# A change to a kernel

A Trainium2 kernel in raw Bass. Each change is traced through the code before it is run; then its result is given, and at the end why.

## The inputs

From the reference program:

~~~python
D_MODEL = 1024
BATCH = 1
SEQ = 512
DEPTH = 2
HEAD_DIM = 64
N_GROUPS = 4
GROUP_WIDTH = D_MODEL // N_GROUPS
D_MIX = N_GROUPS * GROUP_WIDTH
A_Q_HEADS = GROUP_WIDTH // HEAD_DIM
A_KV_HEADS = 2
D_Q_HEADS = GROUP_WIDTH // HEAD_DIM
D_KV_HEADS = 2
B_HEADS = GROUP_WIDTH // HEAD_DIM
C_HEADS = GROUP_WIDTH // HEAD_DIM
CONV_WIDTH = 3
WINDOW = 128
BLOCK = 128
GRID_W = 64
AXIS_DIM = HEAD_DIM // 2
ROPE_THETA = 10000.0
D_FF = 4 * D_MODEL
LN_EPS = 1e-5
RMS_EPS = 1e-6
DN_ALPHA = (2 * DEPTH) ** 0.25
DN_BETA = (8 * DEPTH) ** -0.25
NEG_INF = -1e30
SPLIT_SIZES = (
    A_Q_HEADS * HEAD_DIM, A_KV_HEADS * HEAD_DIM, A_KV_HEADS * HEAD_DIM,
    GROUP_WIDTH, GROUP_WIDTH, GROUP_WIDTH,
    GROUP_WIDTH,
    D_Q_HEADS * HEAD_DIM, D_KV_HEADS * HEAD_DIM, D_KV_HEADS * HEAD_DIM,
)
D_IN_PROJ = 2048
kernel_name = 'hymba_style_hybrid_encoder'
_drawn_inputs = setup_inputs
def setup_inputs(seed: int = 0) -> dict:
    key = jax.random.key(seed)
    ks = jax.random.split(key, 16)
    f32 = jnp.float32
    nrm = lambda k, shape: jax.random.normal(k, shape, dtype=f32)
    return {
        'x': nrm(ks[0], (BATCH, SEQ, D_MODEL)),
        'ln_in_g': 1.0 + 0.02 * nrm(ks[1], (D_MODEL,)),
        'ln_in_b': 0.02 * nrm(ks[2], (D_MODEL,)),
        'w_in': nrm(ks[3], (DEPTH, D_MODEL, D_IN_PROJ)) * D_MODEL ** -0.5,
        'conv_w': nrm(ks[4], (DEPTH, CONV_WIDTH, GROUP_WIDTH)) * CONV_WIDTH ** -0.5,
        'sink': 0.5 * nrm(ks[5], (DEPTH, A_Q_HEADS)),
        'qn_g': 1.0 + 0.02 * nrm(ks[6], (DEPTH, HEAD_DIM)),
        'kn_g': 1.0 + 0.02 * nrm(ks[7], (DEPTH, HEAD_DIM)),
        'grp_g': 1.0 + 0.02 * nrm(ks[8], (DEPTH, D_MIX)),
        'w_out': nrm(ks[9], (DEPTH, D_MIX, D_MODEL)) * (D_MIX ** -0.5) * DN_BETA,
        'ln1_g': 1.0 + 0.02 * nrm(ks[10], (DEPTH, D_MODEL)),
        'ln1_b': 0.02 * nrm(ks[11], (DEPTH, D_MODEL)),
        'w1': nrm(ks[12], (DEPTH, D_MODEL, D_FF)) * (D_MODEL ** -0.5) * DN_BETA,
        'w2': nrm(ks[13], (DEPTH, D_FF, D_MODEL)) * (D_FF ** -0.5) * DN_BETA,
        'ln2_g': 1.0 + 0.02 * nrm(ks[14], (DEPTH, D_MODEL)),
        'ln2_b': 0.02 * nrm(ks[15], (DEPTH, D_MODEL)),
    }
def setup_inputs(seed=0):
    import zlib
    import numpy as np
    out = dict(_drawn_inputs(seed))
    spreads = {}
    factors = {'sink': 8.0, 'qn_g': 8.0, 'kn_g': 8.0, 'grp_g': 5.751}
    for name, (base, spread) in spreads.items():
        noise = np.random.default_rng([zlib.crc32(name.encode()), seed]).standard_normal(out[name].shape)
        drawn = base * np.exp(spread * noise) if base else spread * noise
        out[name] = __import__('jax').numpy.asarray(drawn.astype(out[name].dtype))
    for name, factor in factors.items():
        out[name] = (out[name] * factor).astype(out[name].dtype)
    return out
~~~

## The kernel

This version passes the check below. Parts that the changes do not touch are left out, as marked.

~~~python
import math
from contextlib import ExitStack
import numpy as np
import concourse.bass as bass
from concourse import mybir
F32 = mybir.dt.float32
F32R = mybir.dt.float32r
ALU = mybir.AluOpType
ACT = mybir.ActivationFunctionType
AX_X = mybir.AxisListType.X
P = 128
D_MODEL = 1024
SEQ = 512
DEPTH = 2
HEAD_DIM = 64
GROUP = 256
# ... lines 17 to 26 left out
KT = D_MODEL // P
BANK = 512
BLOCK = 2048
RAW = 2
RING = 4
# ... lines 32 to 51 left out
QK = GROUP + P
QK_HEADS = QK // HEAD_DIM
UNITS = 32
# ... lines 55 to 57 left out
PER_LAYER = dict(
# ... lines 59 to 63 left out
    rope_cos=TOK, rope_sin=2 * TOK, qk_roped=2 * TOK, tk_copied=2 * TOK, aq_hi=4, aq_lo=4, bu_copied=2,
    conv_step=8, conv_out=2, group_square=4, square_added=2, square_sum=2,
# ... lines 66 to 72 stand in the diff
    return 2 * kv + j
def gain_column(b, j):
    return COL_GRP + 2 + j if b == IN_BLOCKS + 1 else COL_HEADS + 2 * (b - IN_BLOCKS - 2) + j
def unit(u):
    qb, j, kv = (u % 16) // 4, (u // 2) % 2, u % 2
    if u >= 16:
        return True, j, kv, qb, 0, TOK
    return False, j, kv, qb, max(0, qb - 1), min(TOK, qb + 2)
STAGES = 4
PAIRS = UNITS // 2
EARLY = 3
def pair(p):
# ... lines 85 to 92 stand in the diff
for _g in range(3):
    SIDE_STEPS.update({4 * _g + _t: w_items(_g, _t, _t + 1) for _t in range(TOK)})
# ... lines 95 to 100 left out
def sides_of(step):
    return range(FIRST_OF[step], FIRST_OF[step] + len(SIDE_STEPS[step])) if step in SIDE_STEPS else ()
# ... lines 103 to 108 left out
def build(nc, x_in, w_in, cols_in, rows_in, qk_gain_in, rope_in, dist_in, dft_in, head_dft_in, ident_first_in, out):
    ctx = ExitStack()
    with ctx:
        sems = {}
# ... lines 113 to 117 left out
        def place(name, shape, dt=F32, at=None):
            size = 4 * math.prod(shape[1:])
            offset = top[0] if at is None else at
            t = nc.alloc_sbuf_tensor_at(name, list(shape), dt, offset=offset)
            if at is None:
                top[0] += (size + 31) // 32 * 32
                assert top[0] <= nc.sbuf_usable_end, (name, top[0])
            return t, offset
        x, _ = place("x", [P, TOK, D_MODEL])
        h_hi, at_hi = place("h_hi", [P, KT, SEQ], F32R)
        h_lo, at_lo = place("h_lo", [P, KT, SEQ], F32R)
        mix_hi, _ = place("mix_hi", [P, KT, SEQ], F32R, at=at_hi)
        mix_lo, _ = place("mix_lo", [P, KT, SEQ], F32R, at=at_lo)
        w_raw, _ = place("w_raw", [P, RAW, BLOCK])
        w_hi, _ = place("w_hi", [P, RING, BLOCK], F32R)
        w_lo, _ = place("w_lo", [P, RING, BLOCK], F32R)
        hid_hi, at_hid = place("hid_hi", [P, HALF_KT, 7, HALF_TOK], F32R)
        hid_lo, _ = place("hid_lo", [P, HALF_KT, 7, HALF_TOK], F32R)
# ... lines 136 to 142 left out
        tk = share("tk", [P, TOK, GROUP + P])
        qkr = share("qkr", [P, TOK, QK])
        dv = share("dv", [P, TOK, P])
        dq_odd = share("dq_odd", [P, 2, SEQ], F32R)
        ak_twice, _ = place("ak_twice", [P, TOK, GROUP], at=rest[0])
        dq = share("dq", [P, 2, SEQ])
        dq_lo, _ = place("dq_lo", [P, 2, SEQ], F32R, at=rest[0] - 4 * 2 * SEQ)
        dk_twice, _ = place("dk_twice", [P, TOK, GROUP], at=rest[0])
        dk_lo = share("dk_lo", [P, 2, SEQ], F32R)
        pT = share("pT", [P, 2, BANK])
        y, at_y = place("y", [P, 2, SEQ])
        at_bz = rest[0] + 4 * (STAGES - 1) * BANK
        bz, _ = place("bz", [P, 2, SEQ], F32, at=at_bz)
        stage = share("stage", [P, STAGES, BANK])
        rest[0] = at_bz + 4 * 2 * SEQ
        head_out, _ = place("head_out", [P, 2, GROUP], F32, at=at_bz + 4 * SEQ)
        at_bo = rest[0]
        bo = share("bo", [P, 2, SEQ])
        dq_even, _ = place("dq_even", [P, 2, SEQ], F32R, at=at_bo)
        dk_hi, _ = place("dk_hi", [P, 2, SEQ], F32R, at=at_hid + 4 * TOK * (GROUP + P))
        co, _ = place("co", [P, 2, SEQ], F32, at=at_lo + 4 * 4 * SEQ)
        ak_hi, _ = place("ak_hi", [P, 2, SEQ], F32R, at=at_hi + 4 * 6 * SEQ)
        ak_lo, _ = place("ak_lo", [P, 2, SEQ], F32R, at=at_lo + 4 * 6 * SEQ)
        sqg, _ = place("sqg", [P, 2, SEQ], F32, at=at_y)
        at_sqd = rest[0]
        sqd = share("sqd", [P, 2, QK])
        rope_a = share("rope_a", [P, QK])
# ... lines 170 to 175 stand in the diff
        hid_sum, _ = place("hid_sum", [P, 4, HALF_TOK], F32, at=at_rows)
        qk_gain, _ = place("qk_gain", [P, QK])
        cols, _ = place("cols", [P, N_COLS])
        folded = share("folded", [P, TOK, GROUP])
        dist = share("dist", [P, 3 * P])
        dft, _ = place("dft", [P, TOK // 2, SEQ], F32, at=at_third)
        rope, _ = place("rope", [P, 2, TOK, HEAD_DIM], F32, at=at_third + 4 * (TOK // 2) * SEQ)
        head_dft, _ = place("head_dft", [P, 2, P], F32, at=at_third + 4 * ((TOK // 2) * SEQ + 2 * TOK * HEAD_DIM))
        ident_first, _ = place("ident_first", [P, P + 2 * KT])
        ident, first = ident_first[:, 0:P], ident_first[:, P:P + 2 * KT]
        ones, _ = place("ones", [P, 1])
        half_neg, _ = place("half_neg", [P, TOK * QK_HEADS])
        bn, _ = place("bn", [P, TOK, 2, 6])
        moments, _ = place("moments", [P, TOK, 2])
        row_sum, _ = place("row_sum", [P, 5])
        neg_mean, _ = place("neg_mean", [P, 5])
        row_square, _ = place("row_square", [P, 5])
        var_eps, _ = place("var_eps", [P, TOK])
        rstd, _ = place("rstd", [P, TOK])
        qk_ss, _ = place("qk_ss", [P, TOK, QK_HEADS])
        qk_r, _ = place("qk_r", [P, TOK, QK_HEADS])
        mean_sq, _ = place("mean_sq", [P, 4, TOK])
        group_r, _ = place("group_r", [P, 4, TOK])
        mx, _ = place("mx", [P, 2])
        neg_mx, _ = place("neg_mx", [P, 2])
        p_sum, _ = place("p_sum", [P, 2, 4])
# ... lines 202 to 208 stand in the diff
        w_half_landed = [sem(f"w_half_landed{b}") for b in range(RAW)]
        first_kept = sem("first_kept")
# ... lines 211 to 223 left out
        def twice(heads):
            return heads.rearrange("p (h d) -> p h d", h=2).unsqueeze(2).to_broadcast([P, 2, 2, HEAD_DIM])
        def at_(l, name, n):
            return l * PER_LAYER[name] + n
        def wait(eng, l, name, n):
            eng.wait_ge(sems[name], at_(l, name, n))
        def turn_bank(which, t, half):
            return bank[2 * t + half if which else 4 + half]
        def first_row(which, half):
            return bank[(2, 6)[which] + half]
# ... lines 234 to 241 stand in the diff
            return l * PER_LAYER["w_lo"] + c * CHUNK_OPERANDS + (MLP0 + i)
        def raw_of(i):
# ... lines 244 to 248 left out
        def _(sp):
            def load_weights(b, half):
                c = slice(half * BLOCK // 2, (half + 1) * BLOCK // 2)
# ... lines 252 to 254 left out
            for n in range(2):
                c = slice(n * BANK, (n + 1) * BANK)
# ... lines 257 to 325 left out
        def _(pe):
# ... lines 327 to 370 left out
            for l in range(DEPTH):
# ... lines 372 to 388 left out
                def weights_low(t, kts):
                    for kt in kts:
# ... lines 391 to 393 left out
                        done = pe.matmul(dst, t_hi, m_lo, start=False, stop=kt == KT - 1)
# ... lines 395 to 466 left out
                def scores(u):
                    in_d, j, kv, qb, k0, k1 = unit(u)
# ... lines 469 to 474 left out
                    if u >= 2:
                        wait(pe, l, "probs", u - 1)
# ... lines 477 to 480 left out
                    pe.matmul(dst, both, (dk_lo if in_d else ak_lo)[:, kv, k], start=False, stop=True).then_inc(sems["scores"], 1)
# ... lines 482 to 497 left out
                def side(k):
# ... lines 499 to 502 left out
                    else:
                        before = SIDE[k - 2][0]
                        if before == "s":
                            wait(pe, l, "square_mean", kind_before(k - 2, "s") + 1)
# ... lines 507 to 514 left out
                    elif item[0] == "w":
# ... lines 516 to 518 left out
                        if g == 0:
                            wait(pe, l, "mix_lo", 2)
                        elif g == 1:
                            wait(pe, l, "fourier_lo", 2)
                        else:
                            wait(pe, l, "mix_lo", 2 + 4 * (g - 2) + t + 1)
                        for j in range(2):
                            c = 2 * g + j
                            last = three(b[:], mix_hi[:, c, t * P:(t + 1) * P], mix_lo[:, c, t * P:(t + 1) * P],
                                         *w_cols(IN_BLOCKS + g, j, D_MODEL, n * BANK, BANK), j == 0, j == 1)
                        last.then_inc(sems["products"], 1)
                def turn_stream(t):
                    name, n = {1: ("prob_copied", UNITS), 2: ("mix_lo", 10), 3: ("added", 32)}[t]
# ... lines 532 to 534 left out
                for ct in range(2):
                    wait(pe, l, "freq_copied", ct + 1)
                    done = 0
                    for which, n, at in ((0, HALF // 2 + 1, 0), (1, HALF // 2 - 1, HALF + 1), (0, HALF // 2, 1), (1, HALF // 2, HALF)):
                        last = pe.matmul(bank[4 + ct][:, at:at + 2 * n - 1:2], head_dft[:, which, :],
                                         freq[:, ct, done:done + n], start=True, stop=True)
# ... lines 541 to 552 stand in the diff
                    if u >= 2:
                        wait(pe, l, "prob_copied", u - 1)
# ... lines 555 to 600 stand in the diff
                def hidden(m, kt, t0, t1, first, last):
                    s_hi, s_lo = w_cols(m // 2, kt, 2 * P, (m % 2) * P, P)
                    c = slice(t0 * P, t1 * P)
# ... lines 604 to 612 left out
                def half_product(a, b, dst, t, kt, first):
                    q = slice(t * P, (t + 1) * P)
# ... lines 615 to 619 left out
                    done = pe.matmul(bank[dst + t][:], s_lo, m_hi, start=False, stop=stop, skip_group_check=goes_on)
                    if kt == HALF_KT - 1:
                        done.then_inc(sems["products"], 1)
# ... lines 623 to 680 left out
        def _(act):
            act.dma_start(ident_first[:], ident_first_in).then_inc(ident_landed, 16)
            def split_part(l, b, part, raw=None):
                c = slice(part * PART, (part + 1) * PART)
                done = act.copy(w_hi[:, b % RING, c], (w_raw[:, b % RAW, :] if raw is None else raw)[:, c])
# ... lines 686 to 697 left out
            def stream_high(l, which, t, half):
                wait(act, l, "turned", 8 * which + 2 * t + half + 1)
                src, dst = turned_half(which, t, half)
# ... lines 701 to 738 left out
            with act.Fori(0, DEPTH) as l:
# ... lines 740 to 744 left out
                for t in range(TOK):
# ... lines 746 to 749 left out
                    act.copy(dv[:, t, :], bank[t][:, QK:BANK]).then_inc(sems["dv_copied"], 1)
                split(l, 4, 4)
                split(l, 5, 4)
                for t in range(TOK):
                    wait(act, l, "products", 4 + t + 1)
                    act.copy(tk[:, t, :], bank[4 + t][:, 0:GROUP + P]).then_inc(sems["tk_copied"], 1)
                    act.copy(ak_twice[:, t, :].rearrange("p (h c d) -> p h c d", h=2, c=2),
                             twice(bank[4 + t][:, GROUP + P:BANK])).then_inc(sems["tk_copied"], 1)
                split(l, 6, 8)
                split(l, 7, 8)
                for j in range(2):
                    wait(act, l, "products", 8 + j + 1)
                    for kv in range(2):
                        own = slice(kv * HEAD_DIM, (kv + 1) * HEAD_DIM)
                        act.activation(aq[own, kv, j, :], bank[j][own, :], ACT.Copy, scale=HEAD_DIM ** -0.5).then_inc(sems["aq_hi"], 1)
                split(l, 8, 10)
                for j in range(2):
                    wait(act, l, "products", 10 + j + 1)
                    act.copy(bz[:, j, :], bank[2 + j][:]).then_inc(sems["bu_copied"], 1)
# ... lines 769 to 772 left out
                def square(j, src):
                    act.activation(sqg[:, j, :], src, ACT.Square).then_inc(sems["group_square"], 1)
                def mix_high(g, j, src):
                    c = 2 * g + j
                    act.activation(mix_hi[:, c, :], src, ACT.Copy, scale=cols[:, COL_GRP + c:COL_GRP + c + 1]).then_inc(sems["mix_hi"], 1)
                def exponents(u):
                    in_d, j, kv, qb, k0, k1 = unit(u)
# ... lines 780 to 783 left out
                    if in_d:
                        wait(act, l, "prob_turned", u - STAGES + 1)
                        act.activation(stage[:, u % STAGES, 0:n], bank[u % 2][:, 0:n], ACT.Exp, bias=bias,
                                       scale=HEAD_DIM ** -0.5, accum_out=p_sum[:, quad, i:i + 1]).then_inc(sems["probs"], 1)
                    else:
# ... lines 789 to 791 left out
                        act.activation(stage[:, u % STAGES, 0:n], stage[:, u % STAGES, 0:n], ACT.Exp, bias=bias,
                                       accum_out=p_sum[:, quad, i:i + 1]).then_inc(sems["probs"], 1)
                wait(act, l, "conv_out", 1)
                square(0, bo[:, 0, :])
                for kv in range(2):
                    wait(act, l, "qk_turned", kv + 1)
                    act.copy(ak_hi[:, kv, :], bank[2 + kv][:]).then_inc(sems["k_hi"], 1)
                wait(act, l, "conv_out", 2)
                square(1, bo[:, 1, :])
                for j in range(2):
                    wait(act, l, "qk_turned", 2 + j + 1)
                    act.copy(dq[:, j, :], bank[j][:]).then_inc(sems["dq_copied"], 1)
                def copy_frequencies(ct):
                    wait(act, l, "freq", ct + 1)
                    wait(act, l, "qk_roped", 2 * TOK)
                    act.copy(freq[:, ct, :], bank[4 + ct][:]).then_inc(sems["freq_copied"], 1)
# ... lines 808 to 814 left out
                for kv in range(2):
                    act.copy(dk_hi[:, kv, :], bank[6 + kv][:]).then_inc(sems["k_hi"], 1)
                exponents(1)
# ... lines 818 to 832 stand in the diff
                        act.wait_ge(w_landed[b % RAW], l * (16 * LANDED[b % RAW]) + 16 * (b // RAW + 1))
                        wait(act, l, "products", released)
                    c = slice(half * BLOCK // 2, (half + 1) * BLOCK // 2)
                    done = act.copy(w_hi[:, b % RING, c], w_raw[:, b % RAW, c])
                    if half == 1:
                        done.then_inc(sems["w_hi"], 1)
                def copy_turned(u):
                    _, _, _, _, k0, k1 = unit(u)
                    wait(act, l, "prob_turned", u + 1)
                    if u >= 2:
                        wait(act, l, "attended", u - 1)
                    act.copy(pT[:, u % 2, 0:(k1 - k0) * P], bank[2 + u % 2][:, 0:(k1 - k0) * P]).then_inc(sems["prob_copied"], 1)
                def stream_high_tile(t):
# ... lines 846 to 853 stand in the diff
                    if p in (0, 1):
                        wait(act, l, "fourier_out", p + 1)
# ... lines 856 to 863 stand in the diff
                        j = p // 2 - 1
                        wait(act, l, "mix_lo", 2)
                        wait(act, l, "dq_copied", j + 1)
                        act.copy(dq_even[:, j, :], dq[:, j, :]).then_inc(sems["dq_hi"], 1)
                        act.copy(dq_odd[:, j, :], dq[:, j, :]).then_inc(sems["dq_hi"], 1)
# ... lines 869 to 871 left out
                        split_half(12, p - 6, 24)
# ... lines 873 to 881 stand in the diff
                    if i:
                        wait(act, l, "row_square", i)
                    wait(act, l, "added", n_added)
                    act.activation(junk, x[:, t, :], ACT.Copy, accum_out=row_sum[:, i:i + 1]).then_inc(sems["row_sum"], 1)
                    wait(act, l, "row_sum", i + 1)
                    act.activation(neg_mean[:, i:i + 1], row_sum[:, i:i + 1], ACT.Copy, scale=-1.0 / D_MODEL).then_inc(sems["neg_mean"], 1)
# ... lines 888 to 895 stand in the diff
                stream_high_tile(2)
                stream_high_tile(3)
                def chunk(c, last):
                    def squared(m):
# ... lines 900 to 908 left out
                        act.activation(y[:, m % 2, :], y[:, m % 2, :], ACT.Square).then_inc(sems["hidden_square"], 1)
                        act.wait_ge(sems["hidden_square"], l * 32 + c * KT + (m + 1))
                    def first_quarter(i):
                        act.copy(hid_hi[:, i, A11, :], y[:, 0, 0:HALF_TOK]).then_inc(sems["hidden_hi"], 1)
                    def other_quarters(i):
                        act.copy(hid_hi[:, i, A12:A22 + 1, :], y[:, 1, :].rearrange("p (a n) -> p a n", a=2)).then_inc(sems["hidden_hi"], 1)
                    def sums(i):
                        act.wait_ge(sems["hidden_sum"], l * (16 * CHUNKS) + c * 16 + 4 * (i + 1))
                        act.copy(hid_hi[:, i, S1:S4 + 1, :], hid_sum[:]).then_inc(sems["hidden_hi"], 1)
# ... lines 918 to 942 left out
                def spread_rows(which):
                    for half in range(2):
                        c = slice(which * D_MODEL + half * BANK, which * D_MODEL + (half + 1) * BANK)
                        act.copy(bank[2 * which + half][:], rows[:, c]).then_inc(rows_spread, 1)
                with act.If(l > DEPTH - 2):
                    act.wait_ge(sems["rows"], 16 * 2 * DEPTH)
# ... lines 949 to 974 left out
        def _(dve):
# ... lines 976 to 1063 left out
            def low_half(l, which, t, half):
                wait(dve, l, "h_hi", 8 * which + 2 * t + half + 1)
                src, dst = turned_half(which, t, half)
# ... lines 1067 to 1110 left out
            with dve.Fori(0, DEPTH) as l:
# ... lines 1112 to 1129 left out
                for t in range(TOK):
                    heads = qkr[:, t, :].rearrange("p (h d) -> p h d", h=QK_HEADS)
                    dve.tensor_tensor(heads, heads, qk_r[:, t, :].unsqueeze(2).to_broadcast([P, QK_HEADS, HEAD_DIM]),
                                      ALU.mult).then_inc(sems["qk_unit"], 1)
                for t in range(TOK):
# ... lines 1135 to 1138 left out
                    dve.tensor_tensor(rope_a[:].rearrange("p (h d) -> p h d", h=QK_HEADS), heads,
                                      rope[:, 0:1, t, :].to_broadcast([P, QK_HEADS, HEAD_DIM]), ALU.mult).then_inc(sems["rope_cos"], 1)
# ... lines 1141 to 1143 left out
                    for f in range(2):
                        sines = rope[:, 1, t, :].rearrange("p (a f m) -> p a f m", a=2, f=2)[:, :, f, :]
                        for_heads = sines.unsqueeze(1).to_broadcast([P, QK_HEADS, 2, m])
                        src = quarters[:, :, 1 - f, :].rearrange("p (h a) m -> p h a m", a=2)
                        dst = turned[:, :, f, :].rearrange("p (h a) m -> p h a m", a=2)
                        dve.tensor_tensor(dst, src, for_heads, ALU.mult).then_inc(sems["rope_sin"], 1)
                    wait(dve, l, "rope_cos", t + 1)
                    wait(dve, l, "rope_sin", 2 * t + 2)
                    dve.tensor_tensor(qkr[:, t, 0:GROUP], rope_a[:, 0:GROUP], rope_b[:, 0:GROUP], ALU.add).then_inc(sems["qk_roped"], 1)
                    dve.tensor_tensor(dk_twice[:, t, :].rearrange("p (h c d) -> p h c d", h=2, c=2),
                                      twice(rope_a[:, GROUP:QK]), twice(rope_b[:, GROUP:QK]), ALU.add).then_inc(sems["qk_roped"], 1)
# ... lines 1155 to 1170 left out
                for j in range(2):
# ... lines 1172 to 1175 left out
                    dve.tensor_tensor(z, bank[4 + j][:], z, ALU.mult).then_inc(sems["conv_step"], 1)
                    wait(dve, l, "conv_step", 4 * j + 1)
                    dve.tensor_scalar(o, z, tap[1], None, ALU.mult).then_inc(sems["conv_step"], 1)
                    wait(dve, l, "conv_step", 4 * j + 2)
                    dve.scalar_tensor_tensor(out=o[:, 1:SEQ], in0=z[:, 0:SEQ - 1], scalar=tap[0], in1=o[:, 1:SEQ],
                                             op0=ALU.mult, op1=ALU.add).then_inc(sems["conv_step"], 1)
                    wait(dve, l, "conv_step", 4 * j + 3)
                    dve.scalar_tensor_tensor(out=o[:, 0:SEQ - 1], in0=z[:, 1:SEQ], scalar=tap[2], in1=o[:, 0:SEQ - 1],
                                             op0=ALU.mult, op1=ALU.add).then_inc(sems["conv_step"], 1)
                split_gained_half(l, 10, 0)
                split_gained_half(l, 10, 1)
                for j in range(2):
                    wait(dve, l, "products", 14 + j + 1)
                    wait(dve, l, "conv_step", 4 * j + 4)
                    dve.tensor_tensor(bo[:, j, :], bank[6 + j][:], bo[:, j, :], ALU.mult).then_inc(sems["conv_out"], 1)
                for kv in range(2):
                    wait(dve, l, "k_hi", kv + 1)
                    dve.tensor_tensor(ak_lo[:, kv, :], bank[2 + kv][:], ak_hi[:, kv, :].bitcast(F32), ALU.subtract)\
                       .then_inc(sems["k_lo"], 1)
                def mix_low(g, j, src):
                    c = 2 * g + j
                    wait(dve, l, "mix_hi", c + 1)
                    dve.scalar_tensor_tensor(out=mix_lo[:, c, :], in0=src, scalar=cols[:, COL_GRP + c:COL_GRP + c + 1],
# ... lines 1199 to 1228 stand in the diff
                    n = (k1 - k0) * P
                    sl = slice(u % 2, u % 2 + 1)
                    wait(dve, l, "scores", u + 1)
                    if u >= 2:
                        wait(dve, l, "probs", u - 1)
                    if not in_d:
                        head = head_of(j, kv)
                        if u >= STAGES:
                            wait(dve, l, "prob_turned", u - STAGES + 1)
                        d0 = (k0 - qb + 1) * P
                        dve.scalar_tensor_tensor(out=stage[:, u % STAGES, 0:n], in0=dist[:, d0:d0 + n], scalar=2.0 ** (-8.0 * (head + 1) / A_HEADS),
                                                 in1=bank[u % 2][:, 0:n], op0=ALU.mult, op1=ALU.add).then_inc(sems["biased"], 1)
# ... lines 1241 to 1243 left out
                        dve.tensor_scalar(neg_mx[:, sl], mx[:, sl], cols[:, COL_SINK + head:COL_SINK + head + 1], -1.0,
                                          ALU.max, ALU.mult).then_inc(sems["neg_max"], 1)
                    else:
                        dve.reduce_max(mx[:, sl], bank[u % 2][:, 0:n], AX_X).then_inc(sems["row_max"], 1)
                        wait(dve, l, "row_max", u + 1)
                        dve.tensor_scalar(neg_mx[:, sl], mx[:, sl], -HEAD_DIM ** -0.5, None, ALU.mult).then_inc(sems["neg_max"], 1)
# ... lines 1250 to 1253 left out
                def side(k):
# ... lines 1255 to 1260 left out
                    elif item[0] == "w":
# ... lines 1262 to 1268 left out
                        dve.scalar_tensor_tensor(out=xs, in0=b[:], scalar=group_r[:, g, t:t + 1], in1=xs, op0=ALU.mult, op1=ALU.add)\
# ... lines 1270 to 1276 left out
                for kv in range(2):
                    wait(dve, l, "k_hi", 2 + kv + 1)
                    dve.tensor_tensor(dk_lo[:, kv, :], bank[6 + kv][:], dk_hi[:, kv, :].bitcast(F32), ALU.subtract)\
                       .then_inc(sems["k_lo"], 1)
                side(0)
                for ct in range(2):
                    wait(dve, l, "sine_copied", ct + 1)
                    cosine, o = bank[4 + ct], co[:, ct, :]
                    dve.tensor_tensor(o[:, 1:HALF - 1], cosine[:, 1:HALF - 1], sine[:, ct, :], ALU.subtract).then_inc(sems["fourier_step"], 1)
# ... lines 1286 to 1291 stand in the diff
                        if u % 2 == 0:
                            for k in sides_of(p):
                                if SIDE[k][0] == "s":
                                    side(k)
# ... lines 1296 to 1317 stand in the diff
                k = 2 * l + 1
                variance_of_squares(l, 0, 2)
# ... lines 1320 to 1327 left out
                def chunk(c, last):
# ... lines 1329 to 1336 left out
                    def other_quarters(i):
# ... lines 1338 to 1350 left out
                        dve.tensor_tensor(hid_lo[:, i, A12:A22 + 1, :], y[:, 1, :].rearrange("p (a n) -> p a n", a=2),
                                          hid_hi[:, i, A12:A22 + 1, :].bitcast(F32), ALU.subtract).then_inc(sems["hidden_lo"], 1)
                        hidden_high(3 * i + 3)
                        dve.tensor_tensor(hid_lo[:, i, S1:S4 + 1, :], hid_sum[:], hid_hi[:, i, S1:S4 + 1, :].bitcast(F32),
                                          ALU.subtract).then_inc(sems["hidden_lo"], 1)
                    def add(n):
# ... lines 1357 to 1360 left out
                        dve.wait_ge(sems["added"], l * PER_LAYER["added"] + c * CHUNK_ADDS + (32 if before is None else 32 + before + t + 1))
# ... lines 1362 to 1459 left out
        def _(pool):
            def load_params(l):
                pool.dma_start(cols[:], cols_in[bass.ds(l, 1)].rearrange("a p n -> p (a n)")).then_inc(sems["param"], 16)
                pool.dma_start(qk_gain[:], qk_gain_in[bass.ds(l, 1)].to_broadcast([P, QK])).then_inc(sems["param"], 16)
            def load_rows(k):
                pool.wait_ge(sems["normed"], 8 * k)
                pool.dma_start(rows[:], rows_in[bass.ds(k - 1, 1)].to_broadcast([P, 2 * D_MODEL])).then_inc(sems["rows"], 16)
# ... lines 1467 to 1472 left out
            def split_low(l, b):
                wait(pool, l, "w_hi", b + 1)
                pool.tensor_tensor(w_lo[:, b % RING, :], w_raw[:, b % RAW, :], w_hi[:, b % RING, :].bitcast(F32),
                                   ALU.subtract).then_inc(sems["w_lo"], 1)
            def split_low_part(l, b, part):
# ... lines 1478 to 1482 left out
                c = slice(part * PART, (part + 1) * PART)
                pool.tensor_tensor(w_lo[:, b % RING, c], w_raw[:, b % RAW, c], w_hi[:, b % RING, c].bitcast(F32),
                                   ALU.subtract).then_inc(sems["w_lo" if last else "w_lo_part"], 1)
# ... lines 1486 to 1495 left out
            split_low_part(0, 1, 2)
# ... lines 1497 to 1503 stand in the diff
                for g in range(2):
                    wait(pool, l, "group_square", 2 * g + 2)
                    pool.tensor_tensor(sqg[:, 0, :], sqg[:, 0, :], sqg[:, 1, :], ALU.add).then_inc(sems["square_added"], 1)
                    if g == 1:
                        for j in range(2):
                            wait(pool, l, "mix_hi", 2 + j + 1)
                            pool.tensor_tensor(mix_lo[:, 2 + j, :], co[:, j, :], mix_hi[:, 2 + j, :].bitcast(F32), ALU.subtract)\
# ... lines 1511 to 1516 stand in the diff
                        layer_norm_rstd(2 * l + 1, q - 5, q - 4)
                    if q == 0:
                        for j in range(2):
# ... lines 1520 to 1525 stand in the diff
                        pool.dma_start(dq_even[HEAD_DIM:P, :, :], dq_lo[0:HEAD_DIM, :, :]).then_inc(sems["dq_moved"], 16)
                        pool.dma_start(dq_odd[0:HEAD_DIM, :, :], dq_lo[HEAD_DIM:P, :, :]).then_inc(sems["dq_moved"], 16)
                    if q == 2:
                        wait(pool, l, "w_lo", 12)
# ... lines 1530 to 1534 left out
                layer_norm_rstd(2 * l + 1, 2)
# ... lines 1536 to 1542 stand in the diff
                pool.wait_ge(last_scaled, 2 * t + half + 1)
                c = slice(half * BANK, (half + 1) * BANK)
                pool.tensor_tensor(x[:, t, c], x[:, t, c], rows[:, D_MODEL + half * BANK:D_MODEL + (half + 1) * BANK],
                                   ALU.add).then_inc(last_normed, 1)
            layer_norm_rstd(2 * DEPTH, 0, 2)
# ... lines 1548 to 1550 left out
            layer_norm_rstd(2 * DEPTH, 2, 3)
            add_offset(2, 0)
            add_offset(2, 1)
            layer_norm_rstd(2 * DEPTH, 3)
# ... lines 1555 to 1636 left out
~~~

## The check

Each version is built for the chip and then run in the instruction-level simulator with its race detector on. The run must end, and the outputs must be finite and agree with the reference within bounds. A version can fail by a data race, a semaphore race, a deadlock, NaN or inf, wrong values, a read of memory that it has not written, or a refusal by the build. The simulator fills memory that was never written with NaN and refuses most reads of bytes that still belong to an earlier tile.

## Change 1, to the kernel above

~~~diff
--- before.py
+++ after.py
@@ -66,7 +66,7 @@
     mix_hi=12, mix_lo=10, fourier_lo=2, square_mean=10, group_rstd=10,
     qk_turned=6, k_hi=4, k_lo=4, dq_copied=2, dq_hi=4, dq_lo=2, dq_moved=32, freq=2, freq_copied=2, mixed=2, sine_copied=2, folded=2, fourier_step=4, fourier_out=2,
     scores=UNITS, biased=16, row_max=UNITS, neg_max=UNITS, sink_exp=16, probs=UNITS, denom=4,
-    inv_denom=8, head_out=8, out_square=8, mix_turned=8, prob_turned=UNITS, prob_copied=UNITS, attended=UNITS,
+    inv_denom=8, inv_widened=8, inv_turned=8, inv_copied=8, head_out=8, out_square=8, out_square_added=8, quad_sum=8, prob_turned=UNITS, prob_copied=UNITS, attended=UNITS,
     added=4 * 8 + CHUNKS * CHUNK_ADDS, relu=32, hidden_square=32, hidden_sum=16 * CHUNKS, hidden_hi=12 * CHUNKS, hidden_lo=12 * CHUNKS,
 )
 def head_of(j, kv):
@@ -85,8 +85,12 @@
     return [u for u in (2 * p, 2 * p + 1) if 0 <= u < UNITS]
 def quad_scaled_in(step):
     return (step - 3) // 2 if step >= 3 and step % 2 else None
-def quad_turned_in(step):
+def quad_inverted_in(step):
+    return quad_scaled_in(step + 1)
+def quad_high_in(step):
     return quad_scaled_in(step - 1)
+def quad_mean_in(step):
+    return quad_scaled_in(step - 2)
 def w_items(g, t0=0, t1=TOK):
     return [("w", g, t, n) for t in range(t0, t1) for n in range(2)]
 SIDE_STEPS = {-1: [("s", 0)]}
@@ -170,6 +174,8 @@
         rope_b = share("rope_b", [P, QK])
         freq, _ = place("freq", [P, 2, BANK], F32, at=at_sqd)
         head_square, _ = place("head_square", [P, GROUP], F32, at=at_sqd)
+        inv_rows, _ = place("inv_rows", [P, GROUP], F32, at=at_sqd + 4 * GROUP)
+        inv_wide, _ = place("inv_wide", [P, GROUP], F32, at=at_sqd + 4 * 2 * GROUP)
         sine, _ = place("sine", [P, 2, SEQ - HALF], F32, at=at_sqd + 4 * 2 * BANK)
         rows, at_rows = place("rows", [P, 2 * D_MODEL])
         aq, _ = place("aq", [P, 2, 2, SEQ], F32R, at=at_rows)
@@ -202,7 +208,6 @@
         sink_e, _ = place("sink_e", [P, 2, 4])
         den, _ = place("den", [P, 2, 4])
         inv, _ = place("inv", [P, 2, 4])
-        head_ss, _ = place("head_ss", [P, 2])
         bank = [ctx.enter_context(nc.psum_tensor(f"bank{i}", [P, BANK], F32)) for i in range(8)]
         x_landed = [sem(f"x_landed{t}") for t in range(TOK)]
         x_half_landed = [sem(f"x_half_landed{n}") for n in range(2)]
@@ -234,8 +239,8 @@
         def turned_half(which, t, half):
             place_in_h = (slice(None), slice(4 * half, 4 * half + 4), slice(t * P, (t + 1) * P))
             return turn_bank(which, t, half)[:].rearrange("p (c n) -> p c n", c=4), place_in_h
-        def turned_quad(q):
-            src = bank[4 + q % 2][:, GROUP:].rearrange("p (c n) -> p c n", c=2)
+        def quad_out(q):
+            src = head_out[:, q % 2, :].rearrange("p (c n) -> p c n", c=2)
             g, t = 2 + q // 4, q % 4
             return src, (slice(None), slice(2 * g, 2 * g + 2), slice(t * P, (t + 1) * P))
         def operand(l, c, i):
@@ -541,12 +546,15 @@
                         done += n
                     last.then_inc(sems["mixed"], 1)
                 side(0)
-                def turn_quad(q):
-                    wait(pe, l, "head_out", q + 1)
+                def turn_inverse(q):
+                    wait(pe, l, "inv_widened", q + 1)
                     for j in range(2):
-                        last = pe.transpose(bank[4 + q % 2][:, GROUP + j * P:GROUP + (j + 1) * P],
-                                            head_out[:, q % 2, j * P:(j + 1) * P], ident)
-                    last.then_inc(sems["mix_turned"], 1)
+                        last = pe.transpose(bank[4 + q % 2][:, GROUP + j * P:GROUP + (j + 1) * P], inv_wide[:, j * P:(j + 1) * P], ident)
+                    last.then_inc(sems["inv_turned"], 1)
+                def sum_quad(q):
+                    wait(pe, l, "out_square_added", q + 1)
+                    pe.matmul(bank[4 + q % 2][:, GROUP:GROUP + 1], head_square[:, 0:P], ones[:], start=True, stop=True)\
+                      .then_inc(sems["quad_sum"], 1)
                 def turn_probs(u):
                     _, _, _, _, k0, k1 = unit(u)
                     wait(pe, l, "probs", u + 1)
@@ -555,46 +563,48 @@
                     for i in range(k1 - k0):
                         last = pe.transpose(bank[2 + u % 2][:, i * P:(i + 1) * P], stage[:, u % STAGES, i * P:(i + 1) * P], ident)
                     last.then_inc(sems["prob_turned"], 1)
-                def take_values(u):
-                    in_d, j, kv, qb, k0, k1 = unit(u)
-                    wait(pe, l, "prob_copied", u + 1)
-                    if u == 0:
+                def take_values(p):
+                    in_d, j, _, _, k0, k1 = unit(2 * p)
+                    wait(pe, l, "prob_copied", 2 * p + 2)
+                    if p == 0:
                         wait(pe, l, "fourier_out", 2)
-                    if u % 4 == 0 and u >= 8:
-                        wait(pe, l, "mix_lo", 2 + u // 4 - 1)
-                    c = (2 * j + kv) * HEAD_DIM
+                    if p % 2 == 0 and p >= 4:
+                        wait(pe, l, "square_mean", 2 + p // 2 - 1)
                     for i in range(k1 - k0):
-                        v = dv[:, k0 + i, kv * HEAD_DIM:(kv + 1) * HEAD_DIM] if in_d else \
-                            tk[:, k0 + i, 2 * P + kv * HEAD_DIM:2 * P + (kv + 1) * HEAD_DIM]
-                        last = pe.matmul(bank[4 + (u // 4) % 2][:, c:c + HEAD_DIM], pT[:, u % 2, i * P:(i + 1) * P], v,
-                                         start=(i == 0), stop=(i == k1 - k0 - 1))
-                    last.then_inc(sems["attended"], 1)
+                        for kv in range(2):
+                            d = slice(kv * HEAD_DIM, (kv + 1) * HEAD_DIM)
+                            v = dv[:, k0 + i, d] if in_d else tk[:, k0 + i, 2 * P + kv * HEAD_DIM:2 * P + (kv + 1) * HEAD_DIM]
+                            done = pe.matmul(bank[4 + (p // 2) % 2][d, j * P:(j + 1) * P], v, pT[:, kv, i * P:(i + 1) * P],
+                                             start=(i == 0), stop=(i == k1 - k0 - 1))
+                            if i == k1 - k0 - 1:
+                                done.then_inc(sems["attended"], 1)
                 for p in range(PAIRS):
                     for u in pair(p):
                         if u >= 2:
                             scores(u)
                     for k in sides_of(p):
                         side(k)
-                    for u in pair(p - 2):
-                        take_values(u)
-                    if quad_turned_in(p) is not None:
-                        turn_quad(quad_turned_in(p))
+                    if p >= 2:
+                        take_values(p - 2)
+                    if quad_scaled_in(p) is not None:
+                        turn_inverse(quad_scaled_in(p))
+                    if quad_high_in(p) is not None:
+                        sum_quad(quad_high_in(p))
                     for u in pair(p - 1):
                         turn_probs(u)
                 wait(pe, l, "probs", UNITS)
                 turn_half(l, 1, 0, 0)
-                for u in pair(PAIRS - 2):
-                    take_values(u)
+                take_values(PAIRS - 2)
                 for u in pair(PAIRS - 1):
                     turn_probs(u)
-                turn_quad(6)
+                sum_quad(6)
                 turn_half(l, 1, 0, 1)
-                for u in pair(PAIRS - 1):
-                    take_values(u)
+                take_values(PAIRS - 1)
+                turn_inverse(7)
                 last_sides = list(sides_of(PAIRS))
                 side(last_sides[0])
-                turn_quad(7)
                 side(last_sides[1])
+                sum_quad(7)
                 turn_stream(1)
                 side(last_sides[2])
                 side(last_sides[3])
@@ -818,15 +828,18 @@
                 for ct in range(2):
                     wait(act, l, "mixed", ct + 1)
                     act.copy(sine[:, ct, :], bank[4 + ct][:, HALF:SEQ]).then_inc(sems["sine_copied"], 1)
+                def copy_inverse(q):
+                    wait(act, l, "inv_turned", q + 1)
+                    if q >= 1:
+                        wait(act, l, "head_out", q)
+                    act.copy(inv_rows[:], bank[4 + q % 2][:, GROUP:]).then_inc(sems["inv_copied"], 1)
                 def square_head_out(q):
                     wait(act, l, "head_out", q + 1)
                     if q >= 1:
-                        wait(act, l, "out_square", q)
-                    act.activation(head_square[:], head_out[:, q % 2, :], ACT.Square,
-                                   accum_out=head_ss[:, q % 2:q % 2 + 1]).then_inc(sems["out_square"], 1)
+                        wait(act, l, "quad_sum", q)
+                    act.activation(head_square[:], head_out[:, q % 2, :], ACT.Square).then_inc(sems["out_square"], 1)
                 def mix_high_quad(q):
-                    wait(act, l, "mix_turned", q + 1)
-                    src, dst = turned_quad(q)
+                    src, dst = quad_out(q)
                     act.copy(mix_hi[dst], src).then_inc(sems["mix_hi"], 1)
                 def split_half(b, half, released):
                     if half == 0:
@@ -846,8 +859,8 @@
                     stream_high(l, 1, t, 0)
                     stream_high(l, 1, t, 1)
                 for p in range(PAIRS):
-                    if quad_turned_in(p) is not None:
-                        square_head_out(quad_turned_in(p))
+                    if quad_high_in(p) is not None:
+                        square_head_out(quad_high_in(p))
                     for u in pair(p):
                         if u >= 2:
                             exponents(u)
@@ -856,8 +869,10 @@
                         wait(act, l, "square_sum", 1)
                         square(p, co[:, p, :])
                         act.copy(mix_hi[:, 2 + p, :], co[:, p, :]).then_inc(sems["mix_hi"], 1)
-                    if quad_turned_in(p) is not None:
-                        mix_high_quad(quad_turned_in(p))
+                    if quad_high_in(p) is not None:
+                        mix_high_quad(quad_high_in(p))
+                    if quad_scaled_in(p) is not None:
+                        copy_inverse(quad_scaled_in(p))
                     for u in pair(p - 1):
                         copy_turned(u)
                     if p in (2, 4):
@@ -873,9 +888,10 @@
                     if p in (9, 10):
                         split_half(13, p - 9, 32)
                 square_head_out(6)
+                mix_high_quad(6)
                 for u in pair(PAIRS - 1):
                     copy_turned(u)
-                mix_high_quad(6)
+                copy_inverse(7)
                 stream_high_tile(0)
                 def row_moments(i, t, n_added):
                     junk = y[:].rearrange("p a n -> p (a n)")
@@ -888,8 +904,9 @@
                     wait(act, l, "neg_mean", i + 1)
                     act.activation(junk, x[:, t, :], ACT.Square, bias=neg_mean[:, i:i + 1], accum_out=row_square[:, i:i + 1])\
                        .then_inc(sems["row_square"], 1)
+                wait(act, l, "head_out", 8)
+                mix_high_quad(7)
                 square_head_out(7)
-                mix_high_quad(7)
                 stream_high_tile(1)
                 row_moments(0, 2, 30)
                 row_moments(1, 3, 32)
@@ -1199,30 +1216,33 @@
                                              in1=mix_hi[:, c, :].bitcast(F32), op0=ALU.mult, op1=ALU.subtract).then_inc(sems["mix_lo"], 1)
                 def mean_square(dst, src, done):
                     dve.tensor_scalar(dst, src, ALPHA ** 2 / GROUP, ALPHA ** 2 * RMS_EPS, ALU.mult, ALU.add).then_inc(sems["square_mean"], 1)
-                def scale_quad(q):
+                def invert_quad(q):
                     b = q % 2
-                    wait(dve, l, "attended", 4 * q + 4)
+                    wait(dve, l, "probs", 4 * q + 4)
+                    if q >= 2:
+                        wait(dve, l, "inv_widened", q - 1)
                     total = p_sum[:, b, :]
                     if q < 4:
                         dve.tensor_tensor(den[:, b, :], p_sum[:, b, :], sink_e[:, b, :], ALU.add).then_inc(sems["denom"], 1)
                         wait(dve, l, "denom", q + 1)
                         total = den[:, b, :]
                     dve.reciprocal(inv[:, b, :], total).then_inc(sems["inv_denom"], 1)
-                    wait(dve, l, "inv_denom", q + 1)
+                def scale_quad(q):
+                    b = q % 2
+                    wait(dve, l, "attended", 4 * q + 4)
+                    wait(dve, l, "inv_copied", q + 1)
                     if q >= 2:
                         wait(dve, l, "out_square", q - 1)
-                        wait(dve, l, "mix_turned", q - 1)
-                    dve.tensor_tensor(head_out[:, b, :].rearrange("p (h d) -> p h d", h=4),
-                                      bank[4 + b][:, 0:GROUP].rearrange("p (h d) -> p h d", h=4),
-                                      inv[:, b, :].unsqueeze(2).to_broadcast([P, 4, HEAD_DIM]), ALU.mult).then_inc(sems["head_out"], 1)
+                    dve.tensor_tensor(head_out[:, b, :], bank[4 + b][:, 0:GROUP], inv_rows[:], ALU.mult).then_inc(sems["head_out"], 1)
+                def mean_quad(q):
+                    g, t = 2 + q // 4, q % 4
+                    wait(dve, l, "quad_sum", q + 1)
+                    mean_square(mean_sq[:, g, t:t + 1], bank[4 + q % 2][:, GROUP:GROUP + 1], q)
                 def mix_low_quad(q):
-                    g, t = 2 + q // 4, q % 4
-                    wait(dve, l, "out_square", q + 1)
                     if q == 0:
                         wait(dve, l, "fourier_lo", 2)
-                    mean_square(mean_sq[:, g, t:t + 1], head_ss[:, q % 2:q % 2 + 1], q)
                     wait(dve, l, "mix_hi", 4 + q + 1)
-                    src, dst = turned_quad(q)
+                    src, dst = quad_out(q)
                     dve.tensor_tensor(mix_lo[dst], src, mix_hi[dst].bitcast(F32), ALU.subtract).then_inc(sems["mix_lo"], 1)
                 def row_maximum(u):
                     in_d, j, kv, qb, k0, k1 = unit(u)
@@ -1286,6 +1306,8 @@
                     dve.tensor_tensor(o[:, SEQ - 1:HALF - 1:-1], cosine[:, 1:HALF - 1], sine[:, ct, :], ALU.add).then_inc(sems["fourier_step"], 1)
                     dve.tensor_copy(o[:, 0:HALF:HALF - 1], cosine[:, 0:HALF:HALF - 1]).then_inc(sems["fourier_out"], 1)
                 for p in range(PAIRS):
+                    if quad_mean_in(p) is not None:
+                        mean_quad(quad_mean_in(p))
                     for u in pair(p):
                         if u >= 2:
                             row_maximum(u)
@@ -1296,22 +1318,27 @@
                     for k in sides_of(p):
                         if SIDE[k][0] == "w":
                             side(k)
-                    if quad_turned_in(p) is not None:
-                        mix_low_quad(quad_turned_in(p))
+                    if quad_high_in(p) is not None:
+                        mix_low_quad(quad_high_in(p))
+                    if quad_inverted_in(p) is not None:
+                        invert_quad(quad_inverted_in(p))
                     if quad_scaled_in(p) is not None:
                         scale_quad(quad_scaled_in(p))
                     if p in (4, 6):
                         split_gained_half(l, 11, (p - 4) // 2)
                     if p == 14:
                         normalise_first(l, 0)
+                invert_quad(7)
+                mix_low_quad(6)
                 normalise_first(l, 1)
-                mix_low_quad(6)
+                mean_quad(6)
                 scale_quad(7)
                 stream_low(l, 1, 0)
                 last_sides = list(sides_of(PAIRS))
                 side(last_sides[0])
                 mix_low_quad(7)
                 side(last_sides[1])
+                mean_quad(7)
                 stream_low(l, 1, 1)
                 side(last_sides[2])
                 side(last_sides[3])
@@ -1497,7 +1524,7 @@
             split_low_part(0, 1, 3)
             load_params(0)
             layer_norm_rstd(0, 3)
-            with pool.Fori(0, DEPTH) as l:
+            for l in range(DEPTH):
                 wait(pool, l, "qk_eps", TOK)
                 power(qk_r[:].rearrange("p t h -> p (t h)"), qk_ss[:].rearrange("p t h -> p (t h)"), TOK * QK_HEADS)\
                     .then_inc(sems["qk_rstd"], 1)
@@ -1511,6 +1538,13 @@
                                 .then_inc(sems["fourier_lo"], 1)
                     wait(pool, l, "square_mean", g + 1)
                     power(group_r[:, g, :], mean_sq[:, g, :], TOK).then_inc(sems["group_rstd"], 1)
+                def widen_inverse(q):
+                    wait(pool, l, "inv_denom", q + 1)
+                    if q >= 1:
+                        wait(pool, l, "inv_turned", q)
+                    pool.tensor_copy(inv_wide[:].rearrange("p (h d) -> p h d", h=4),
+                                     inv[:, q % 2, :].unsqueeze(2).to_broadcast([P, 4, HEAD_DIM])).then_inc(sems["inv_widened"], 1)
+                widen_inverse(0)
                 for q in range(8):
                     g, t = q // 4, q % 4
                     if q in (5, 6):
@@ -1520,6 +1554,11 @@
                             wait(pool, l, "dq_hi", 2 * j + 2)
                             pool.tensor_tensor(dq_lo[:, j, :], dq[:, j, :], dq_even[:, j, :].bitcast(F32), ALU.subtract).then_inc(sems["dq_lo"], 1)
                         wait(pool, l, "dq_lo", 2)
+                    wait(pool, l, "out_square", q + 1)
+                    pool.tensor_tensor(head_square[:, 0:P], head_square[:, 0:P], head_square[:, P:GROUP], ALU.add)\
+                        .then_inc(sems["out_square_added"], 1)
+                    if q < 7:
+                        widen_inverse(q + 1)
                     wait(pool, l, "square_mean", 2 + q + 1)
                     power(group_r[:, 2 + g, t:t + 1], mean_sq[:, 2 + g, t:t + 1], 1).then_inc(sems["group_rstd"], 1)
                     if q == 0:
@@ -1536,7 +1575,7 @@
                 load_params(l + 1)
                 wait(pool, l, "hidden_lo", 12 * CHUNKS)
                 load_rows(2 * l + 2)
-                with pool.If(l < DEPTH - 1):
+                if l < DEPTH - 1:
                     layer_norm_rstd(2 * l + 2)
             pool.wait_ge(sems["rows"], 16 * 2 * DEPTH)
             def add_offset(t, half):
~~~

### Trace

Step 1. The hunks in order, with what each touches.
- `PER_LAYER`: `mix_turned` goes. `inv_widened`, `inv_turned`, `inv_copied`, `out_square_added` and `quad_sum` come, 8 each.
- Schedule helpers: `quad_turned_in` becomes `quad_inverted_in`, `quad_high_in` and `quad_mean_in`.
- SBUF: `inv_rows` and `inv_wide` at `at_sqd` plus 1024 and 2048 bytes; `head_ss` is removed.
- `turned_quad` (PSUM) becomes `quad_out` (`head_out` in SBUF).
- PE: `turn_quad` becomes `turn_inverse` and `sum_quad`, both in columns from `GROUP` of `bank[4 + q % 2]`. `take_values` works by pair with V stationary. The step order and tail change.
- ACT: `copy_inverse` is new; `square_head_out` loses its accumulator; the order and tail change.
- DVE: `scale_quad` splits into `invert_quad` and `scale_quad`, and `mean_quad` comes out of `mix_low_quad`; the order changes.
- Pool: the layer loop becomes a Python loop, with `widen_inverse` and an add on `head_square`.

Step 2. Helpers. `quad_scaled_in` gives quad 0 at step 3, quad 1 at step 5, quad 6 at step 15. So quad q is inverted at step 2q+2, scaled at 2q+3, high at 2q+4 and averaged at 2q+5. For quad 0 these are 2, 3, 4 and 5. Quad 7, and the later parts of quad 6, sit in the tails.

Step 3. Does the overlay of `inv_rows` and `inv_wide` clobber live data? `sqd` is 2·384·4 = 3072 bytes, and `inv_wide` ends at exactly 3072. Both lie under `freq` (4096 bytes), which PE reads for `mixed`. Pool's first write waits `inv_denom` 1. DVE issues that inside its pair loop, after `wait(dve, l, "sine_copied", ct + 1)`, and ACT made that copy after `mixed`. The `freq` reads therefore precede it. ACT itself waited for `mixed` before it writes `inv_rows`. The overlay is ordered.

Step 4. Is the new layout right? Pair p has j = p % 2 and quad p//2. The matmul puts V's 64 columns on partitions kv·64 onward and 128 tokens in columns j·128 onward. `inv_wide` column (2j+kv)·64+d holds head `head_of(j, kv)`; transposing half j puts (kv, d) on partitions and tokens in columns. Both operands of `scale_quad` share that layout, and chunk 2g+j of `mix_hi` receives the same (kv, d) rows.

`sum_quad` takes the j halves added, sums over partitions and yields one value per token: the 256-wide sum. The two kv groups of `take_values` interleave with starts in one bank, but they occupy quadrants 0-1 and 2-3, and the Trainium skill's PSUM page makes groups in different quadrants independent. The arithmetic holds.

Step 5. Can PE overwrite a bank still being read? Quad 2 reuses bank 4 at p = 4 after `square_mean` 2+2-1 = 3, which is `mean_quad(0)`. That DVE instruction follows `scale_quad(0)`, which waited for `inv_copied` 1. All three readers of quad 0 are closed before the bank is rewritten. In between, PE steps 5 and 6 treat quad 1 in bank 5. No conflict shows in the printed lines; the banks used by the sides are left out.

Step 6. Do the new cross-engine waits permit progress? PE step 4, from the new loop: scores of units 8 and 9, sides, `take_values(2)`, then `sum_quad(0)` because `quad_high_in(4)` = 0, and only then `turn_probs(6)` and `turn_probs(7)`. `sum_quad(0)` begins with `wait(pe, l, "out_square_added", q + 1)`, value 1. That increment comes from Pool, so Pool's path to it decides.

Step 7. Pool at q = 0. Before the loop, `widen_inverse(0)` needs `inv_denom` 1, issued by DVE at step 2 after `probs` 4. Inside the loop, the block `if q == 0:` comes first: `wait(pool, l, "dq_hi", 2 * j + 2)` for j = 0 and 1, thus values 2 and 4, then `wait(pool, l, "dq_lo", 2)`. Only below that stand `wait(pool, l, "out_square", q + 1)` and the add that increments `out_square_added`. So `out_square_added` 1 requires `dq_hi` 4.

Step 8. Who brings `dq_hi` to 4? ACT, under `if p in (2, 4):`, with `j = p // 2 - 1` and two increments each. Step 2 brings it to 2 and step 4 brings it to 4. `PER_LAYER` has `dq_hi=4`, so the printed increments account for all of them.

In ACT step 4 the order is: `square_head_out(0)`, exponents of 8 and 9, `mix_high_quad(0)`, then `for u in pair(p - 1): copy_turned(u)`, then the `if p in (2, 4):` block. With p = 4 the pair is units 6 and 7, and `copy_turned(6)` waits `prob_turned` 7.

Step 9. Who brings `prob_turned` to 7? `turn_probs(6)`, which PE executes in step 4 after `sum_quad(0)`. The cycle is:
- PE holds at `out_square_added` 1, in front of `turn_probs(6)`.
- Pool holds at `dq_hi` 4, in front of the add for quad 0.
- ACT holds at `prob_turned` 7, in front of the `dq_hi` increments of j = 1.

Each engine's stream is in order, so no one can pass its own wait. The skill's TensorE page lets weight loads move ahead of matmuls, but keeps the matmuls themselves in program order; `turn_probs(6)` cannot overtake.

Step 10. Could counts left from before meet one of these waits? In layer 0 all counts start at zero. `out_square_added` has one writer, the Pool add. `prob_turned` is at 6 after PE step 3, which turned pair 2 (units 4 and 5). `dq_hi` is at 2. Each wait is short, by one for the first two and by two for the last.

Does the previous version have the cycle? There, PE step 4 held `turn_quad(0)` on `head_out`, which DVE supplied without Pool; Pool's wait for `dq_hi` stood in nobody's way at that point. The new Pool add is what puts the `dq_hi` wait on PE's path.

Step 11. Do the engines reach that point? PE step 3 needs `inv_widened` 1, behind Pool's `square_mean` 2, whose PE side falls in a step left out. If that side came later than step 3, PE would stop even sooner, again by a hang. DVE at step 3 has `attended` 4 from `take_values(0)` and `take_values(1)`, and `inv_copied` 1 from ACT's `copy_inverse(0)`, so `head_out` 1 arrives and ACT enters step 4 as described.

Step 12. Remaining places. `pool.tensor_copy` and the add touch only SBUF, as GpSimd must. `head_square` is rewritten only after `quad_sum` q. The `head_out` slot is reused by quad q+2 after `out_square` q+1. ACT issued `mix_high_quad(q)` after that square, but DVE's own `mix_low_quad(q)` waits `mix_hi` 4+q+1 and precedes `scale_quad(q+2)`. In the tail, `scale_quad(7)` follows `mix_low_quad(6)`, and slot 1 was released by quad 5 likewise. Pool's Python loop uses the same absolute thresholds as PE's Python loop.

Step 13. Weighing. No data race or wrong value appears in the printed lines before step 4 of layer 0. The three-way cycle among PE, Pool and ACT holds on every schedule, because each wait stands ahead of the increment the next engine needs. The forecast is a hang in the first layer at quad 0, with PE stopped at `sum_quad(0)`.

Verdict before the run: it deadlocks (chance of passing: 3 in 100).

### Result

The version deadlocked.

~~~text
DeadlockException: Deadlock detected!
simulate(): machine quiescent with 11 timeline(s) still parked — deadlock:
  Core 0: ACT waits for PE, PE waits for PL, PL waits for ACT.
  The program has branches, so an instruction said to be still to come may never run.
  Core 0: ACT is stuck at I-6178 (EventSemaphore, just before kernel.py:857): prob_turned (Sem195) is 6 and must be >= 7. PE I-1351 (Matmult, kernel.py:564) would add 1, but comes 4 instructions after I-1346, where PE is stuck; 57 more instructions would add to it.
  Core 0: PE is stuck at I-1346 (Matmult, kernel.py:556): out_square_added (Sem193) is 0 and must be >= 1. PL I-8995 (TensorTensor, kernel.py:1558) would add 1, but comes 2 instructions after I-8992, where PL is stuck; 15 more instructions would add to it.
  Core 0: PL is stuck at I-8992 (TensorTensor, kernel.py:1555): dq_hi (Sem170) is 2 and must be >= 4. ACT I-6137 (TensorCopy, kernel.py:882) adds 1 on each pass of its loop, and ACT is stuck in that loop at I-6178; 3 more instructions would add to it.
  Core 0: SP is stuck at I-9223 (FusedRegOps, just before kernel.py:276): w_lo (Sem121) is 11 and must be >= 12. PL I-9019 (TensorTensor, kernel.py:1502) would add 1, but comes 17 instructions after I-8992, where PL is stuck; 35 more instructions would add to it.
  Core 0: DVE is stuck
~~~

## Trying a fix

Step 9 found this ring: ACT at prob_turned 6 of 7, PE at out_square_added 0 of 1, Pool at dq_hi 2 of 4. Quad 0's add must precede the `dq_hi` waits; moving the `dq_lo` block below `widen_inverse(q + 1)` also frees `inv_widened` 2.

~~~diff
--- before.py
+++ after.py
@@ -1550,4 +1550,9 @@
                     if q in (5, 6):
                         layer_norm_rstd(2 * l + 1, q - 5, q - 4)
+                    wait(pool, l, "out_square", q + 1)
+                    pool.tensor_tensor(head_square[:, 0:P], head_square[:, 0:P], head_square[:, P:GROUP], ALU.add)\
+                        .then_inc(sems["out_square_added"], 1)
+                    if q < 7:
+                        widen_inverse(q + 1)
                     if q == 0:
                         for j in range(2):
@@ -1555,9 +1560,4 @@
                             pool.tensor_tensor(dq_lo[:, j, :], dq[:, j, :], dq_even[:, j, :].bitcast(F32), ALU.subtract).then_inc(sems["dq_lo"], 1)
                         wait(pool, l, "dq_lo", 2)
-                    wait(pool, l, "out_square", q + 1)
-                    pool.tensor_tensor(head_square[:, 0:P], head_square[:, 0:P], head_square[:, P:GROUP], ALU.add)\
-                        .then_inc(sems["out_square_added"], 1)
-                    if q < 7:
-                        widen_inverse(q + 1)
                     wait(pool, l, "square_mean", 2 + q + 1)
                     power(group_r[:, 2 + g, t:t + 1], mean_sq[:, 2 + g, t:t + 1], 1).then_inc(sems["group_rstd"], 1)
~~~

Pool now needs only `out_square` 1, which ACT issues at the head of step 4, and `inv_denom` 2, which DVE issues in step 4. PE then turns units 6 and 7, and ACT brings `dq_hi` to 4. Counts and space stay as they were, and both DMAs still follow `dq_lo` 2. The remaining risk is a later hang at `layer_norm_rstd` for q = 5 or 6, whose waits are not printed, or a hidden race. The printed order favours a pass. Chance of passing: 77 in 100.

The patched version passed the check.

The pass confirms that `out_square_added` 1 no longer waits on `dq_hi` 4; the patched version was not run on a chip. It cures the fault. Both subtracts now also stand behind the add and `widen_inverse(1)`, where the one for j = 0 could start at `dq_hi` 2. The "must" in the forecast is too wide: with the orders of PE and ACT left as they are, only the wait for `dq_hi` 4 had to follow the add, since `dq_hi` stood at 2 with `out_square_added` still at 0. One "only" in the forecast is false: `widen_inverse(1)` also waits `inv_turned` 1, which PE gives in step 3. `layer_norm_rstd` at q = 5 and 6 still precedes the add.

## Why change 1 failed

The rule comes from the code and the message: a wait holds everything after it on its engine. Before the change no printed wait of PE in that step needed Pool's work from behind its `dq_hi` wait (`fourier_lo` 2 comes ahead of it), so the place of that wait was harmless. The waits are ordinary semaphore waits, so a chip would likely hang too; the Trainium skill's page on hangs names an unsatisfiable set of waits as a cause.

The trace in hindsight. Steps 7 to 10 decided it and hold. Step 11 left the side that feeds `square_mean` 2 open because its lines are left out; the result settles it, since Pool passed that wait and stopped later. One remark in step 5 is loose: by the printed loop, `take_values(2)` and `take_values(3)`, which fill bank 5 for quad 1, run in PE steps 4 and 5, and step 6 already writes quad 2's values to bank 4. The wait on `square_mean` 3 covers that write, so the conclusion stands. In step 10, "without Pool" holds for the waits of `scale_quad` alone: the DVE side before it in step 3 reads `group_r`, which Pool writes ahead of its `dq_hi` wait, so that comparison stands too. The patched version passed with the rest of the order as traced.

To carry over. When a change puts a new instruction of one engine on another engine's path, list every wait that stands ahead of it in its own stream and check that none needs, directly or through a third engine, work the waiting engine issues later.
